# A change to a kernel

A Trainium2 kernel in raw Bass. Each change is traced through the code before it is run; then its result is given, and at the end why.

## The inputs

From the reference program:

~~~python
D_MODEL = 1024
BATCH = 1
SEQ = 1024
DEPTH = 2
SSM_WIDTH = D_MODEL // 2
SSM_GROUP = 16
SSM_GROUPS = SSM_WIDTH // SSM_GROUP
SSM_STATE = 64
DT_MIN = 1e-3
DT_MAX = 1e-1
N_HEADS = 8
QK_NOPE = 64
QK_ROPE = 32
QK_DIM = QK_NOPE + QK_ROPE
V_DIM = 64
Q_LORA = 256
KV_LORA = 128
ROPE_BASE = 10000.0
Q_BLOCK = 128
D_FF = -(-8 * D_MODEL // (3 * 256)) * 256
N_MOD = 6
EPS = 1e-6
IN_SIZES = (SSM_WIDTH, Q_LORA, KV_LORA, QK_ROPE, D_MODEL, D_MODEL)
IN_COLS = SSM_WIDTH + Q_LORA + KV_LORA + QK_ROPE + 2 * D_MODEL
kernel_name = "hybrid_s5_mla_adaln_trunk"
~~~

The reference program's inputs, by name, type and shape:

~~~text
x: float32 [1, 1024, 1024]
c: float32 [1, 1024]
positions: int32 [1, 1024]
w_ada: float32 [2, 1024, 6144]
b_ada: float32 [2, 6144]
norm1_g: float32 [2, 1024]
w_in: float32 [2, 1024, 2976]
ssm_a_re: float32 [2, 32, 64]
ssm_a_im: float32 [2, 32, 64]
ssm_log_dt: float32 [2, 32]
ssm_b_re: float32 [2, 32, 64, 16]
ssm_b_im: float32 [2, 32, 64, 16]
ssm_c_re: float32 [2, 32, 16, 64]
ssm_c_im: float32 [2, 32, 16, 64]
ssm_d: float32 [2, 512]
w_glu: float32 [2, 512, 512]
b_glu: float32 [2, 512]
w_a_out: float32 [2, 512, 1024]
q_norm_g: float32 [2, 256]
w_uq: float32 [2, 256, 768]
kv_norm_g: float32 [2, 128]
w_uk: float32 [2, 128, 512]
w_uv: float32 [2, 128, 512]
w_b_out: float32 [2, 512, 1024]
w_out: float32 [2, 1024, 1024]
norm2_g: float32 [2, 1024]
w_gate: float32 [2, 1024, 2816]
w_up: float32 [2, 1024, 2816]
w_down: float32 [2, 2816, 1024]
final_g: float32 [1024]
~~~

## The kernel

This version passes the check below. Parts that the changes do not touch are left out, as marked.

~~~python
from contextlib import ExitStack
import math
import numpy as np
import concourse.bass as bass
from concourse import mybir
from concourse.alu_op_type import AluOpType as ALU
ACT = mybir.ActivationFunctionType
F32 = mybir.dt.float32
F32R = mybir.dt.float32r
BF16 = mybir.dt.bfloat16
I32 = mybir.dt.int32
P = 128
# ... lines 13 to 26 left out
    def __init__(self, sem, per_layer, before=0):
        self.sem, self.per_layer, self.before = sem, per_layer, before
# ... lines 29 to 43 left out
def trunk(nc, x, c, positions, w_ada, b_ada, norm1_g, w_in, ssm_a_re, ssm_a_im, ssm_log_dt, ssm_b_re,
# ... lines 45 to 47 left out
    SEQ = x.shape[1]
# ... lines 49 to 59 left out
    CHUNKS = FT // 2
    SPLIT = (0, SSM, SSM + Q_LORA, SSM + Q_LORA + KV_LORA, SSM + Q_LORA + KV_LORA + QK_ROPE)
    assert (D, SEQ, SSM, G, N_STATE, M, Q_LORA, KV_LORA, HEADS) == (1024, 1024, 512, 32, 64, 16, 256, 128, 8)
    assert CH * M == P and FT % 2 == 0 and CHUNKS % 2 == 1
    U_U = 0
    U_GATE = 4
    U_CKV, U_CQ, U_KR = 20, 21, 23
    LATENTS = ((2,), (0, 1))
    LATENT_ORDER = (2, 0, 1)
    U_HEAD = 24
    U_GLU = 32
    U_MERGE = 34
    U_OUT = 42
    U_FFN = 50
    UNITS = U_FFN + 3 * FT
    assert UNITS % 2 == 0
    xs_dram = nc.dram_tensor("xs_scratch", (P, KT, SEQ), F32, kind="Internal").ap()
    gate_dram = nc.dram_tensor("gate_scratch", (2 * KT, P, SEQ), F32, kind="Internal").ap()
    u_dram = nc.dram_tensor("u_scratch", (P, G, CH, M), F32, kind="Internal").ap()
    ctx = ExitStack()
    with ctx:
        base = (nc.sbuf_base + 63) // 64 * 64
        where = [base]
        itemsize = {F32: 4, F32R: 4, BF16: 2, I32: 4}
        def sb(name, shape, dt=F32):
            size = itemsize[dt] * int(np.prod(shape[1:]))
            t = nc.alloc_sbuf_tensor_at(name, list(shape), dt, offset=where[0])
            where[0] += (size + 31) // 32 * 32
            assert where[0] <= nc.sbuf_usable_end, (name, where[0])
            return t
        ident = sb("ident", [P, P])
        ones_col = sb("ones_col", [P, 1])
        mean_col = sb("mean_col", [P, 1])
        eps_col = sb("eps_col", [P, 1])
        sgn = sb("sgn", [P, 1])
        nsgn = sb("nsgn", [P, 1])
        rope_sb = sb("rope_sb", [P, ROPE_ROWS])
        cols = sb("cols", [P, DEPTH, ROWS])
        pcol = sb("pcol", [P, ROWS])
        c_act = sb("c_act", [P, KT])
        mod = sb("mod", [P, 6, KT])
        a1 = sb("a1", [P, KT])
        a2 = sb("a2", [P, KT])
        std = sb("std", [P, 2, TT])
        rstd = sb("rstd", [P, 2, TT])
        neg_max = sb("neg_max", [P, 2])
        row_sum = sb("row_sum", [P, 2])
        row_inv = sb("row_inv", [P, 2])
        mask = sb("mask", [P, TT, SEQ], BF16)
        tq = sb("tq", [P, SEQ])
        tk = sb("tk", [P, SEQ])
        raw = sb("raw", [P, 2, 1024])
        whi = sb("whi", [P, 2, 1024], F32R)
        wlo = sb("wlo", [P, 2, 1024], F32R)
        b_st = sb("b_st", [P, G, M])
        b_sw = sb("b_sw", [P, G, M])
        c_raw = sb("c_raw", [P, 2, 4, P])
        a_raw = sb("a_raw", [G, 2, 2, N_STATE])
        d_raw = sb("d_raw", [G, CH, M])
        ldt = sb("ldt", [P, G])
        zero = where[0]
        K = 1024
        def place(kib):
            where[0] = zero + kib * K
        place(0)
        ada_raw = sb("ada_raw", [P, 2, 1024])
        ada_acc = sb("ada_acc", [P, 1024])
        place(12)
        latn_hi = sb("latn_hi", [P, 3, SEQ], F32R)
        k_hi = sb("k_hi", [P, 2, SEQ], F32R)
        place(128)
        latn_lo = sb("latn_lo", [P, 3, SEQ], F32R)
        k_lo = sb("k_lo", [P, 2, SEQ], F32R)
        place(32)
        h_hi = sb("h_hi", [P, KT, SEQ], F32R)
        h_lo = sb("h_lo", [P, KT, SEQ], F32R)
        x_sb = sb("x_sb", [P, KT, SEQ])
        place(96)
        uc = sb("uc", [P, G, CH, M])
        place(96)
        lat = sb("lat", [P, 3, SEQ])
        lat_sq = sb("lat_sq", [P, 3, SEQ])
        lat_rb = sb("lat_rb", [P, 2, SEQ])
        place(32)
        kr_t = sb("kr_t", [P, 2, SEQ])
        place(128)
        sq_sum = sb("sq_sum", [P, SEQ])
        place(128)
        gst = sb("gst", [P, 2, SEQ])
        t_ring = sb("t_ring", [P, 2, SEQ])
        rb = sb("rb", [P, SEQ])
        place(0)
        v_hi = sb("v_hi", [P, TT, P], F32R)
        v_lo = sb("v_lo", [P, TT, P], F32R)
        q_f = sb("q_f", [P, SEQ])
        place(32)
        q_hi = sb("q_hi", [P, 2, SEQ], F32R)
        q_lo = sb("q_lo", [P, 2, SEQ], F32R)
        probs = sb("probs", [P, 3, SEQ])
        pt_hi = sb("pt_hi", [P, 2, TT, 2 * P], F32R)
        pt_lo = sb("pt_lo", [P, 2, TT, 2 * P], F32R)
        pt_f = sb("pt_f", [P, 2, HALF])
        assert where[0] <= zero + 96 * K
        place(96)
        o_hi = sb("o_hi", [P, PAIRS, SEQ], F32R)
        o_lo = sb("o_lo", [P, PAIRS, SEQ], F32R)
        place(0)
        yc = sb("yc", [P, CH, SSM])
        be = sb("be", [P, 2, 4, CH, M])
        m_v2 = sb("m_v2", [P, 2, 4, CH, M])
        m_1 = sb("m_1", [P, 2, 4, CH, M])
        m_2 = sb("m_2", [P, 2, 4, CH, M])
        m_tmp = sb("m_tmp", [P, 2, 4, CH, M])
        mt_1 = sb("mt_1", [P, 2, 4, P])
        mt_2 = sb("mt_2", [P, 2, 4, P])
        toe = sb("toe", [P, 2, 4, P])
        toe_col = sb("toe_col", [P, 4, M])
        shift = sb("shift", [P, P + (CH - 1) * M])
        ub = sb("ub", [P, 2, 4, P])
        ut = sb("ut", [P, 2, 4, NC])
        rot_b = sb("rot_b", [P, 2, 4, NC])
        z_tmp = sb("z_tmp", [P, 3, 4, NC])
        g_sb = sb("g_sb", [P, 4, NC])
        pq = sb("pq", [P, 2, 4, NC + 1])
        powers = sb("powers", [P, 2, 3, G, 16])
        pw_s = sb("pw_s", [P, 2, G, CH + 1])
        pw_down = sb("pw_down", [P, 4, G, CH])
        assert where[0] <= zero + 96 * K
        place(128)
        c_st = sb("c_st", [P, G, M])
        c_sw = sb("c_sw", [P, G, M])
        c_n = sb("c_n", [P, G, M])
        bb = sb("bb", [P, G, M])
        bb_sw = sb("bb_sw", [P, G, M])
        d_t = sb("d_t", [P, G])
        a_t = sb("a_t", [P, 2, G])
        sm = sb("sm", [P, 20, G])
        trig = sb("trig", [P, 6, G])
        assert where[0] <= zero + 148 * K
        place(16)
        yt = sb("yt", [P, 4, SEQ])
        y_hi = sb("y_hi", [P, 4, SEQ], F32R)
        y_lo = sb("y_lo", [P, 4, SEQ], F32R)
        glu_s = sb("glu_s", [P, 2, SEQ])
        place(0)
        yg_hi = sb("yg_hi", [P, 4, SEQ], F32R)
        place(128)
        yg_lo = sb("yg_lo", [P, 4, SEQ], F32R)
        m_sum = sb("m_sum", [P, SEQ])
        place(16)
        gl = sb("gl", [P, 2, SEQ])
        m_ab = sb("m_ab", [P, 2, SEQ])
        mg_hi = sb("mg_hi", [P, KT, SEQ], F32R)
        mg_lo = sb("mg_lo", [P, KT, SEQ], F32R)
        place(0)
        hid_hi = sb("hid_hi", [P, 2, 2, SEQ], F32R)
        hid_lo = sb("hid_lo", [P, 2, 2, SEQ], F32R)
        place(128)
        silu = sb("silu", [P, 2, SEQ])
        place(32)
        x_in = sb("x_in", [P, TT, D])
        prow = sb("prow", [P, DEPTH, P])
        pos_i = sb("pos_i", [P, SEQ], I32)
        pos_f = sb("pos_f", [P, SEQ])
        posq_i = sb("posq_i", [P, TT], I32)
        posq_i2 = sb("posq_i2", [P, TT], I32)
        posq_f = sb("posq_f", [P, 2, TT])
# ... lines 227 to 231 left out
        place(12)
# ... lines 233 to 235 left out
        place(32)
# ... lines 237 to 242 left out
        def count(name, per_layer, before=0, credit=0):
# ... lines 244 to 250 left out
        w_lo_done = count("w_lo_done", UNITS, credit=1)
# ... lines 252 to 295 left out
        kr_done = count("kr_done", 3)
        kr_hi_done = count("kr_hi_done", 2)
        kr_ready = count("kr_ready", 2)
# ... lines 299 to 305 left out
        q_rot = count("q_rot", 2 * PAIRS)
        q_hi_done = count("q_hi_done", 2 * PAIRS)
# ... lines 308 to 362 left out
        def wait(eng, counter, l, n):
            eng.wait_ge(counter.sem, counter.at(l, n))
# ... lines 365 to 369 left out
        def unit_ready(eng, l, n, q=0):
            eng.wait_ge(w_lo_done.sem, w_lo_done.at(l, n + 1) + 2 * q)
# ... lines 372 to 380 left out
        PLAIN = [(lambda t: t, lambda t: t)]
        HEAD = head_pieces(None)
# ... lines 383 to 398 left out
        def split_lo(pool, l, n, q=0, pieces=PLAIN):
            s = n % 2
            pool.wait_ge(w_hi_done.sem, w_hi_done.at(l, n + 1) + 2 * q)
            for dst, src in pieces:
                last = pool.tensor_tensor(dst(wlo[:, s, :]), src(raw[:, s, :]), dst(whi[:, s, :].bitcast(F32)),
                                          ALU.subtract)
            last.then_inc(w_lo_done.sem, 1)
        def load_unit(sp, l, n, parts, q=0):
            s = n % 2
            sp.wait_ge(w_lo_done.sem, w_lo_done.at(l, max(n - 1, 0)) + 2 * q)
# ... lines 409 to 430 left out
        def _(sp):
# ... lines 432 to 457 left out
            with sp.Fori(0, DEPTH) as l:
# ... lines 459 to 503 left out
                with sp.Fori(0, PAIRS) as i:
                    for j in range(2):
                        uq = w_uq[l][:, bass.ds((2 * i + j) * QK_DIM, QK_DIM)].rearrange("(k p) n -> p k n", p=P)
                        pair_w = (w_uk, w_uv)[j][l][:, bass.ds(i * P, P)]
                        load_unit(sp, l, U_HEAD + j,
# ... lines 509 to 517 left out
                apart(sp)
                with sp.Fori(0, 4) as i:
                    for j in range(2):
                        sp.wait_ge(s5_pe.sem, s5_pe.at(l, j) + 2 * i)
                        src = u_dram[:, bass.ds((2 * i + j) * 4, 4)].rearrange("c g j m -> c g (j m)")
                        sp.dma_start(ub[:, j, :, :], src).then_inc(ub_loaded[j].sem, 16)
                apart(sp)
                with sp.Fori(0, 4) as i:
                    for j in range(2):
                        col = bass.ds((2 * i + j) * P, P)
                        dst = raw[:, j, :].rearrange("p (k n) -> p k n", k=8)
                        load_unit(sp, l, U_MERGE + j,
                                  [(dst[:, 0:4, :], w_a_out[l][:, col].rearrange("(k p) n -> p k n", p=P)),
                                   (dst[:, 4:8, :], w_b_out[l][:, col].rearrange("(k p) n -> p k n", p=P))], i)
                        if j == 0:
                            wait(sp, glu_mul, l, 4)
                            wait(sp, gst_spilled[0], l, 16 * KT)
                            wait(sp, gst_spilled[1], l, 16 * KT)
                        sp.wait_ge(mg_free.sem, mg_free.at(l, j) + 2 * i)
                        for side in range(2):
                            src = gate_dram[bass.ds(2 * i + (j + side * KT), 1)].rearrange("o p n -> (o p) n")
                            sp.dma_start(gl[:, side, :], src).then_inc(gl_loaded.sem, 16)
                apart(sp)
                with sp.Fori(0, 2) as i:
                    for j in range(4):
                        load_unit(sp, l, U_OUT + j, tile_unit(j, w_out[l], bass.ds((i * 4 + j) * P, P)), 2 * i)
                        if j == 1:
                            wait(sp, unit_used, l, U_OUT)
                        for k in ((), range(0, 4), (4, 5), (6, 7))[j]:
                            load_ada(1 - l, bass.ds(i * D, D), k, l, ada_used.at(l, 4 * KT + k - 1) + KT * i)
                def ffn_unit(n, w, col):
                    return tile_unit(n, w[l], col)
                def down_unit(n, rows, d):
                    src = w_down[l][rows, d * 4 * P:(d + 1) * 4 * P].rearrange("(k p) n -> k p n", p=P)
                    return [(raw[:, n % 2, k * 4 * P:(k + 1) * 4 * P], src[k]) for k in range(2)]
                for a in range(2):
                    for w_i, w in enumerate((w_gate, w_up)):
                        n = U_FFN + 2 * a + w_i
                        load_unit(sp, l, n, ffn_unit(n, w, slice(a * P, (a + 1) * P)))
                apart(sp)
                with sp.Fori(0, (CHUNKS - 1) // 2) as i:
                    for cc in range(2):
                        n = U_FFN + 4 + 6 * cc
                        for a in range(2):
                            for w_i, w in enumerate((w_gate, w_up)):
                                col = bass.ds((i * 4 + (2 + 2 * cc + a)) * P, P)
                                load_unit(sp, l, n + 2 * a + w_i, ffn_unit(n + 2 * a + w_i, w, col), 6 * i)
                        for d in range(2):
                            rows = bass.ds((i * 4 + 2 * cc) * P, 2 * P)
                            load_unit(sp, l, n + 4 + d, down_unit(n + 4 + d, rows, d), 6 * i)
                for d in range(2):
                    rows = slice((FT - 2) * P, FT * P)
                    load_unit(sp, l, UNITS - 2 + d, down_unit(d, rows, d))
            for t in range(TT):
                sp.wait_ge(fin_ev.sem, t + 1)
                sp.dma_start(out[0, t * P:(t + 1) * P, :], o_row[:, t % 2, :]).then_inc(out_done[t % 2].sem, 16)
            for s in out_done:
                sp.wait_ge(s.sem, 16 * (TT // 2))
        @block.gpsimd
        def _(pool):
            pool.memset(ident[:, :], 0.0).then_inc(pool_const.sem, 1)
            pool.wait_ge(pool_const.sem, 1)
            pool.affine_select(out=ident[:, :], in_=ident[:, :], compare_op=ALU.not_equal, fill=1.0, base=0,
                               pattern=[[-1, P]], channel_multiplier=1).then_inc(pool_const.sem, 1)
            def add_squares(l, occ, k):
                n = (KT - 1) * occ + k
                wait(pool, sq_ready, l, KT * occ + k + 1)
                if k > 1:
                    wait(pool, sq_added, l, n - 1)
                pool.tensor_tensor(sq_sum[:, :], t_ring[:, 0, :] if k == 1 else sq_sum[:, :], t_ring[:, k % 2, :],
                                   ALU.add).then_inc(sq_added.sem, 1)
            for k in range(1, KT):
                add_squares(0, 0, k)
            with pool.Fori(0, DEPTH) as l:
                for n in range(U_GATE):
                    split_lo(pool, l, n)
                apart(pool)
                with pool.Fori(0, 4) as i:
                    for j in range(4):
                        split_lo(pool, l, U_GATE + j, 2 * i)
# ... lines 598 to 605 stand in the diff
                            if last_pair:
                                split_lo(pool, l, U_GLU + tile // 3)
                            else:
                                split_lo(pool, l, U_HEAD + 2 + tile // 3, i, HEAD)
                        pool.wait_ge(pt_hi_done.sem, pt_hi_done.at(l, 2 * tile + 2) + 32 * i)
                        apart(pool)
                        at = (slice(None), tile // 2 % 2, slice(4, 8), slice((tile % 2) * P, (tile % 2 + 1) * P))
                        whole = pt_f[:, tile % 2, :].rearrange("p (k n) -> p k n", k=4)
                        pool.tensor_copy(pt_hi[at], whole).then_inc(pt_split.sem, 1)
                        pool.wait_ge(pt_split.sem, pt_split.at(l, tile + 1) + 16 * i)
                        pool.tensor_tensor(pt_lo[at], whole, pt_hi[at].bitcast(F32), ALU.subtract)\
                            .then_inc(pt_ready[1].sem, 1)
                apart(pool)
                with pool.Fori(0, PAIRS - 1) as i:
                    attention_pair(i, False)
                attention_pair(PAIRS - 1, True)
                wait(pool, s5_dve, l, S5_DVE_STEPS)
                apart(pool)
                with pool.Fori(0, 4) as i:
                    for j in range(2):
                        pool.wait_ge(toe_mm.sem, toe_mm.at(l, j - 1) + 2 * i)
                        grp = bass.ds((i * 2 + j) * 4, 4)
                        step = [9 * j]
                        def by_powers(v, powers):
                            return v[:, grp, powers].unsqueeze(3).broadcast_to([P, 4, CH, M])
                        def by_channels(v):
                            return v[:, grp, :].unsqueeze(2).broadcast_to([P, 4, CH, M])
                        def combine(dst, p_a, v_a, p_b, v_b, powers, op):
                            pool.wait_ge(mat_step.sem, mat_step.at(l, step[0]) + 18 * i)
                            pool.tensor_tensor(m_tmp[:, 0], by_powers(p_a, powers), by_channels(v_a), ALU.mult)\
                                .then_inc(mat_step.sem, 1)
                            pool.tensor_tensor(m_tmp[:, 1], by_powers(p_b, powers), by_channels(v_b), ALU.mult)\
                                .then_inc(mat_step.sem, 1)
                            pool.wait_ge(mat_step.sem, mat_step.at(l, step[0] + 2) + 18 * i)
                            pool.tensor_tensor(dst, m_tmp[:, 0], m_tmp[:, 1], op).then_inc(mat_step.sem, 1)
                            step[0] += 3
                        down = slice(0, CH)
                        re, im, nre, sim = (pw_down[:, t] for t in range(4))
                        combine(be[:, j, :, :, :], re, bb, sim, bb_sw, down, ALU.add)
                        combine(m_v2[:, j], nre, bb_sw, im, bb, down, ALU.add)
                        up = slice(1, CH + 1)
                        (re, im), (nre, sim) = ((t[:, 0], t[:, 1]) for t in (abar_powers, pw_s))
                        pool.wait_ge(s5_pe.sem, s5_pe.at(l, j) + 2 * i)
                        combine(m_1[:, j], nre, c_st, im, c_sw, up, ALU.subtract)
                apart(pool)
                with pool.Fori(0, 4) as i:
                    for j in range(2):
                        split_lo(pool, l, U_MERGE + j, i)
                split_lo(pool, l, U_OUT)
                split_lo(pool, l, U_OUT + 1)
                for n in range(KT):
                    split_lo(pool, l, U_OUT + n + 2)
                    if n:
                        add_squares(l, 1, n)
                apart(pool)
                with pool.Fori(0, CHUNKS - 1) as i:
                    for j in range(6):
                        split_lo(pool, l, U_FFN + 2 + j, 3 * i)
                for n in range(UNITS - 4, UNITS):
                    split_lo(pool, l, n)
                for k in range(1, KT):
                    add_squares(l, 2, k)
        @block.tensor
        def _(pe):
            pe.wait_ge(pool_const.sem, 2)
            pe.wait_ge(const_loaded.sem, 16 * CONSTS)
            for d in range(DEPTH):
                last = pe.transpose(ps[:, 0, d * P:d * P + ROWS], prow[0:ROWS, d, :], ident[0:ROWS, 0:ROWS])
            last.then_inc(cols_mm.sem, 1)
            pe.wait_ge(x_in_loaded.sem, 16 * TT)
            for k in range(KT):
                b = 2 + 2 * (k % 2)
                if k >= 2:
                    pe.wait_ge((xt_act, xt_dve)[k % 2].sem, k // 2)
                for t in range(TT):
                    last = pe.transpose(ps[:, b + t // 4, (t % 4) * P:(t % 4 + 1) * P],
                                        x_in[:, t, k * P:(k + 1) * P], ident[:, 0:P])
                last.then_inc(xt_mm.sem, 1)
            def mod_products():
                for n in range(KT):
# ... lines 686 to 704 left out
            with pe.Fori(0, DEPTH) as l:
# ... lines 706 to 765 left out
                even, odd = U_HEAD % 2, 1 - U_HEAD % 2
# ... lines 767 to 772 left out
                def even_queries(i, ahead):
                    unit_ready(pe, l, U_HEAD + 2 * ahead, i)
# ... lines 775 to 784 left out
                def attention_pair(i, last_pair):
                    def scores(g):
                        head = g // 8
# ... lines 788 to 791 left out
                        for t in range(2):
                            kk = slice(t * HALF, (t + 1) * HALF)
                            first = pe.matmul(ps[:, b + t, :], q_hi[:, head, q], k_hi[:, head, kk], start=True, stop=False)
                            if t == 0 and g in (0, 3):
                                first.then_inc(unit_used.sem, 1)
                            pe.matmul(ps[:, b + t, :], q_hi[:, head, q], k_lo[:, head, kk], start=False, stop=False)
                            last = pe.matmul(ps[:, b + t, :], q_lo[:, head, q], k_hi[:, head, kk], start=False, stop=True)
# ... lines 799 to 826 left out
                    def values():
                        unit_ready(pe, l, U_HEAD + 1, i)
# ... lines 829 to 867 left out
                wait(pe, kr_ready, l, 2)
# ... lines 869 to 1042 left out
        def _(act):
# ... lines 1044 to 1074 left out
            with act.Fori(0, DEPTH) as l:
# ... lines 1076 to 1121 left out
                split_hi(act, l, U_CKV + 4, 0, HEAD)
# ... lines 1123 to 1129 left out
                split_hi(act, l, U_HEAD + 1, 0, HEAD)
                wait(act, kr_done, l, 3)
                for head in range(2):
                    copy(k_hi[64:P, head, :], kr_t[64:P, 0, :]).then_inc(kr_hi_done.sem, 1)
                def even_queries_and_keys(i, ahead):
# ... lines 1135 to 1137 left out
                    for head in range(2):
                        copy(k_hi[0:64, head, :], pair(2, 64 * head, 64 * head + 64)).then_inc(k_hi_done.sem, 1)
                def attention_pair(i, last_pair):
# ... lines 1141 to 1146 left out
                    for g in range(18):
# ... lines 1148 to 1177 left out
                        if g in (1, 4):
                            if last_pair:
                                split_hi(act, l, U_GLU + g // 4)
                            else:
                                split_hi(act, l, U_HEAD + 2 + g // 4, i, HEAD)
# ... lines 1183 to 1290 left out
        def _(dve):
            def lo_of(out, value, hi):
                return dve.tensor_tensor(out, value, hi.bitcast(F32), ALU.subtract)
# ... lines 1294 to 1304 left out
            def ada_product(l, n, k, at_q=0):
# ... lines 1306 to 1310 left out
                else:
                    last = dve.scalar_tensor_tensor(ada_acc[:, :], ada_raw[:, s, :], c_act[:, k:k + 1], ada_acc[:, :],
                                                    ALU.mult, ALU.add)
                last.then_inc(ada_used.sem, 1)
            def modulation(l, n, at_q, dst, bias):
                dve.wait_ge(mod_mm.sem, mod_mm.at(l, n + 1) + at_q)
                apart(dve)
                dve.tensor_tensor(dst, ps[:, 7, 0:KT], bias, ALU.add).then_inc(mod_ready.sem, 1)
# ... lines 1319 to 1327 left out
            def reduce_angle(counted, src, tmp, dst):
                counted(dve.tensor_scalar(tmp, src, 1.0 / (2 * math.pi), ROUND, ALU.mult, ALU.add))
                counted(dve.tensor_scalar(tmp, tmp, ROUND, None, ALU.subtract))
                for part in TWO_PI_PARTS:
                    counted(dve.scalar_tensor_tensor(dst, tmp, -part, src, ALU.mult, ALU.add))
# ... lines 1333 to 1347 left out
            for m in range(2):
                for k in range(KT):
                    ada_product(-1, 4 * KT + m * KT + k, k)
                    if m == 0 and k % 2:
                        dve.wait_ge(xt_mm.sem, k + 1)
                        dve.tensor_copy(x_sb[:, k, :], pair(4)).then_inc(xt_dve.sem, 1)
                    if k % 2 == 0:
                        t = (m * KT + k) // 2
                        link(dve.tensor_scalar(mask_t[:, :], pos_f[:, :], posq_f[:, 0, t:t + 1], 65536.0,
                                               ALU.subtract, ALU.mult))
                        link(dve.scalar_tensor_tensor(mask_t[:, :], pos_lo[:, :], posq_f[:, 1, t:t + 1], mask_t[:, :],
                                                      ALU.subtract, ALU.add))
                        link(dve.tensor_scalar(mask[:, t, :], mask_t[:, :], 0.0, MASKED, ALU.is_gt, ALU.mult))
                modulation(-1, 4 + m, 0, mod[:, m, :], cols[:, 0, ROW_B_ADA + m * KT:ROW_B_ADA + (m + 1) * KT])
            dve.wait_ge(mod_ready.sem, 2)
            dve.scalar_tensor_tensor(a1[:, :], mod[:, 1, :], 1.0, cols[:, 0, ROW_N1:ROW_N1 + KT], ALU.add, ALU.mult)\
                .then_inc(a1_ready.sem, 1)
            dve.wait_ge(act_const.sem, 3)
            link(dve.tensor_tensor(ang_k[:, :], ang_k[:, :], ang_k[:, :], ALU.mult))
            link(dve.tensor_scalar(ang_k[:, :], ang_k[:, :], -2.0, 1.0, ALU.mult, ALU.add))
            link(dve.tensor_scalar(tq[:, :], ang_k[:, :], rope_sb[:, 1:2], rope_sb[:, 3:4], ALU.mult, ALU.add))
            link(dve.scalar_tensor_tensor(tq[:, :], sin_t[:, :], rope_sb[:, 2:3], tq[:, :], ALU.mult, ALU.add))
            link(dve.tensor_scalar(tk[:, :], ang_k[:, :], rope_sb[:, 4:5], None, ALU.mult))
            link(dve.scalar_tensor_tensor(tk[:, :], sin_t[:, :], rope_sb[:, 5:6], tk[:, :], ALU.mult, ALU.add))
            def norm(l, occ, gain):
                wait(dve, std_ready, l, occ + 1)
                dve.reciprocal(rstd[:, 0, :], std[:, 0, :]).then_inc(rstd_ready.sem, 1)
                wait(dve, rb_ready, l, occ + 1)
                def scaled(k):
                    if k >= 2:
                        wait(dve, h_ready, l, KT * occ + k - 1)
                    dve.scalar_tensor_tensor(t_ring[:, k % 2, :], x_sb[:, k, :], gain[:, k:k + 1], rb[:, :],
                                             ALU.mult, ALU.mult).then_inc(t_ready.sem, 1)
                scaled(0)
                for k in range(KT):
                    if k + 1 < KT:
                        scaled(k + 1)
                    wait(dve, h_hi_done, l, KT * occ + k + 1)
                    dve.scalar_tensor_tensor(h_lo[:, k, :], t_ring[:, k % 2, :], mod[:, 3 * occ, k:k + 1],
                                             h_hi[:, k, :].bitcast(F32), ALU.add, ALU.subtract).then_inc(h_ready.sem, 1)
            with dve.Fori(0, DEPTH) as l:
                dve.tensor_copy(pcol[:, :], cols[:, bass.ds(l, 1), :].rearrange("p o r -> p (o r)")).then_inc(pcol_ready.sem, 1)
                wait(dve, a1_ready, l, 0)
                wait(dve, pcol_ready, l, 1)
                norm(l, 0, a1)
                wait(dve, x_spilled, l, 16)
                for j in range(4, CH):
                    if j < CH - 1:
                        wait(dve, u_mm, l, j + 1)
                    else:
                        wait(dve, unit_used, l, U_GATE)
                    dve.tensor_copy(uc[:, :, j, :], ps[:, j, :].rearrange("p (g m) -> p g m", m=M)).then_inc(u_ev_dve.sem, 1)
                apart(dve)
                with dve.Fori(0, 4) as i:
                    for k in range(KT):
                        ada_product(l, k, k, KT * i)
                    modulation(l, 0, i, mod[:, bass.ds(i + 2, 1), :].rearrange("p o k -> p (o k)"),
                               pcol[:, bass.ds((i + 2) * KT, KT)])
                wait(dve, mod_ready, l, 4)
                dve.scalar_tensor_tensor(a2[:, :], mod[:, 4, :], 1.0, pcol[:, ROW_N2:ROW_N2 + KT], ALU.add, ALU.mult)\
                    .then_inc(a2_ready.sem, 1)
                for s in range(2):
                    wait(dve, gst_spilled[s], l, 16 * KT)
                def latent_rms(side):
                    wait(dve, lat_std, l, side + 1)
                    dve.reciprocal(rstd[:, side, :], std[:, side, :]).then_inc(lat_rstd.sem, 1)
                def latent(n):
                    a, side = LATENT_ORDER[n], (n + 1) // 2
                    wait(dve, lat_rb_ready, l, side + 1)
                    dve.scalar_tensor_tensor(lat[:, a, :], lat[:, a, :], pcol[:, ROW_QN + a:ROW_QN + a + 1],
                                             lat_rb[:, side, :], ALU.mult, ALU.mult).then_inc(lat_t.sem, 1)
                def latent_lo(n):
                    a = LATENT_ORDER[n]
                    wait(dve, lat_hi_done, l, n + 1)
                    lo_of(latn_lo[:, a, :], lat[:, a, :], latn_hi[:, a, :]).then_inc(lat_ready.sem, 1)
                latent_rms(0)
                latent(0)
                latent_rms(1)
                latent_lo(0)
                latent(1)
                latent(2)
                latent_lo(1)
                latent_lo(2)
# ... lines 1431 to 1441 stand in the diff
                def queries_lo(i, head, ahead=0):
                    dve.wait_ge(q_hi_done.sem, q_hi_done.at(l, 2 * ahead + head + 1) + 2 * i)
                    lo_of(q_lo[:, head, :], q_f[:, :], q_hi[:, head, :]).then_inc(q_ready.sem, 1)
                def keys_lo(i, ahead=0):
                    for head in range(2):
                        dve.wait_ge(k_hi_done.sem, k_hi_done.at(l, 2 * ahead + head + 1) + 2 * i)
                        lo_of(k_lo[0:64, head, :], pair(2, 64 * head, 64 * head + 64), k_hi[0:64, head, :])\
                            .then_inc(k_ready.sem, 1)
                def attention_pair(i, last_pair):
                    def head_output(m):
                        rows = slice(64 * (m // 2), 64 * (m // 2) + 64)
                        cols_ = slice((m % 2) * HALF, (m % 2 + 1) * HALF)
                        dve.wait_ge(o_hi_done.sem, o_hi_done.at(l, m + 1) + 4 * i)
                        lo_of(o_lo[rows, bass.ds(i, 1), cols_].rearrange("p o n -> p (o n)"), ps[rows, 6 + m % 2, :],
                              o_hi[rows, bass.ds(i, 1), cols_].rearrange("p o n -> p (o n)")).then_inc(o_ready.sem, 1)
                    for g in range(18):
                        if 1 <= g <= 16:
                            r = g - 1
                            dve.wait_ge(p_exp.sem, p_exp.at(l, r + 1) + 16 * i)
                            if r >= 2:
                                dve.wait_ge(p_ready.sem, p_ready.at(l, r - 1) + 16 * i)
                            dve.reciprocal(row_inv[:, r % 2:r % 2 + 1], row_sum[:, r % 2:r % 2 + 1]).then_inc(p_inv.sem, 1)
                        if g >= 2:
                            tile = g - 2
                            dve.wait_ge(pt_hi_done.sem, pt_hi_done.at(l, 2 * tile + 1) + 32 * i)
                            at = (slice(None), tile // 2 % 2, slice(0, 4), slice((tile % 2) * P, (tile % 2 + 1) * P))
                            lo_of(pt_lo[at], ps[:, 4, :].rearrange("p (k n) -> p k n", k=4), pt_hi[at])\
                                .then_inc(pt_ready[0].sem, 1)
                        if g < 16:
                            dve.wait_ge(s_mm.sem, s_mm.at(l, g + 1) + 16 * i)
                            apart(dve)
                            s = pair(2 * (g % 2))
                            dve.tensor_tensor_reduce(out=s, in0=s, in1=mask[:, g % TT, :], scale=1.0, scalar=3e38,
                                                     op0=ALU.add, op1=ALU.min, accum_out=neg_max[:, g % 2:g % 2 + 1])\
                                .then_inc(s_max.sem, 1)
                        if g == 0:
                            for t in range(2):
                                dve.wait_ge(v_hi_done.sem, v_hi_done.at(l, t + 1) + 2 * i)
                                lo_of(v_lo[:, 4 * t:4 * t + 4, :], ps[:, 4 + t, :].rearrange("p (k n) -> p k n", k=4),
                                      v_hi[:, 4 * t:4 * t + 4, :]).then_inc(v_ready.sem, 1)
                        if g == 2:
                            queries(i, 1)
                            queries_lo(i, 1)
                        if g == 17 and not last_pair:
                            queries(i, 0, 1)
                        if g >= 8 and g % 4 == 0:
                            head_output((g - 8) // 4)
                    if not last_pair:
                        queries_lo(i, 0, 1)
                        keys_lo(i, 1)
                    head_output(3)
                queries(0, 0)
                queries_lo(0, 0)
                keys_lo(0)
                apart(dve)
                with dve.Fori(0, PAIRS - 1) as i:
                    attention_pair(i, False)
                attention_pair(PAIRS - 1, True)
                n_s5 = [0]
                def s5(inst, linked=True):
                    inst.then_inc(s5_dve.sem, 1)
                    n_s5[0] += 1
                    if linked:
                        wait(dve, s5_dve, l, n_s5[0])
                wait(dve, s5_loaded, l, 16 * 14)
                wait(dve, s5_pe, l, 1)
                s5(dve.tensor_copy(a_t[:, :, :], ps[:, 0, 0:2 * G].rearrange("p (i g) -> p i g", i=2)), False)
                s5(dve.tensor_copy(d_t[:, :], ps[:, 0, 2 * G:3 * G]), False)
                s5(dve.tensor_copy(c_st[:, :, :], ps[:, 1, :].rearrange("p (g m) -> p g m", m=M)), False)
                s5(dve.tensor_copy(c_sw[:, :, :], ps[:, 2, :].rearrange("p (g m) -> p g m", m=M)))
                ar, ai = a_t[:, 0, :], a_t[:, 1, :]
                v = [sm[:, t, :] for t in range(S_SCI + 1)]
                wait(dve, s5_act, l, 1)
                s5(dve.tensor_tensor(v[S_AD], ar, v[S_DT], ALU.mult))
                s5(dve.tensor_scalar(v[S_AD8], v[S_AD], float(CH), None, ALU.mult))
                assert n_s5[0] == S5_EXP_READY
                s5(dve.tensor_tensor(v[0], ai, v[S_DT], ALU.mult))
                for a, factor in ((0, None), (2, float(CH)), (4, 16.0)):
                    if factor:
                        s5(dve.tensor_scalar(v[a], v[a - 2], factor, None, ALU.mult))
# ... lines 1522 to 1528 left out
                s5(dve.tensor_scalar(cosines, cosines, -2.0, 1.0, ALU.mult, ALU.add))
# ... lines 1530 to 1538 left out
                while m < 16:
# ... lines 1540 to 1544 left out
                    for part, (x_a, x_b), op in ((0, (0, 1), ALU.subtract), (1, (1, 0), ALU.add)):
# ... lines 1546 to 1558 left out
                s5(dve.tensor_scalar(v[S_NR], pw_re[:, :, 1], 1.0, None, ALU.subtract), False)
                s5(dve.tensor_tensor(v[S_T1], ar, ar, ALU.mult), False)
                s5(dve.tensor_tensor(v[S_T2], ai, ai, ALU.mult))
                s5(dve.tensor_tensor(v[S_T1], v[S_T1], v[S_T2], ALU.add))
                s5(dve.reciprocal(v[S_DEN], v[S_T1]))
                for dst, x_a, x_b, op in ((v[S_CR], v[S_NR], pw_im[:, :, 1], ALU.add),
                                          (v[S_CI], pw_im[:, :, 1], v[S_NR], ALU.subtract)):
# ... lines 1566 to 1571 left out
                for dst, x_a, x_b, op in ((bb, b_st, b_sw, ALU.add), (bb_sw, b_sw, b_st, ALU.subtract)):
# ... lines 1573 to 1580 left out
                with dve.Fori(0, 4) as i:
                    for j in range(2):
# ... lines 1583 to 1597 left out
                        for side, (x_a, x_b), op in ((0, (0, 1), ALU.subtract), (1, (1, 0), ALU.add)):
# ... lines 1599 to 1608 left out
                        rot(dve.tensor_tensor(m_2[:, j, :, :, :], by_step(t0), by_step(t1), ALU.subtract))
# ... lines 1610 to 1613 left out
                        rot(dve.tensor_tensor(t2, t0, t1, ALU.add))
                        for g in range(4):
                            rot(dve.tensor_tensor_scan(out=g_sb[:, g, :],
                                                       data0=sm[:, S_MAG8, bass.ds(first_group + g, 1)].broadcast_to([P, NC]),
                                                       data1=z_tmp[:, 2, g, :], initial=0.0, op0=ALU.mult, op1=ALU.add),
                                g == 3)
                        dve.wait_ge(toe_mm.sem, toe_mm.at(l, j + 1) + 2 * i)
                        for g in range(4):
                            last = dve.scalar_tensor_tensor(
                                toe[:, j, g, :].rearrange("p (j m) -> p j m", m=M),
                                ident[:, 0:P].rearrange("p (j m) -> p j m", m=M), d_t[:, bass.ds(first_group + g, 1)],
                                ps[:, 2, :].rearrange("p (j g m) -> p g j m", g=4, m=M)[:, g], ALU.mult, ALU.add)
# ... lines 1626 to 1630 left out
                for q in range(4):
                    wait(dve, y_hi_done, l, q + 1)
                    lo_of(y_lo[:, q, :], yt[:, q, :], y_hi[:, q, :]).then_inc(y_ready.sem, 1)
                for n in range(4):
# ... lines 1635 to 1637 left out
                    lo_of(yg_lo[:, n, :], glu_s[:, n % 2, :], yg_hi[:, n, :]).then_inc(yg_ready.sem, 1)
                apart(dve)
                with dve.Fori(0, 4) as i:
                    for j in range(2):
# ... lines 1642 to 1647 left out
                        dve.tensor_tensor(m_sum[:, :], m_ab[:, 0, :], m_ab[:, 1, :], ALU.add).then_inc(mg_step.sem, 1)
                        dve.wait_ge(mg_hi_done.sem, mg_hi_done.at(l, j + 1) + 2 * i)
                        tile = bass.ds(2 * i + j, 1)
                        lo_of(mg_lo[:, tile, :].rearrange("p o n -> p (o n)"), m_sum[:, :],
# ... lines 1652 to 1654 left out
                with dve.Fori(0, 2) as i:
                    for j in range(4):
# ... lines 1657 to 1659 left out
                        dve.scalar_tensor_tensor(x_tile, pair(2 * (j % 2)), mod[:, 2, tile], x_tile, ALU.mult, ALU.add)\
# ... lines 1661 to 1667 left out
                dve.scalar_tensor_tensor(a1[:, :], mod[:, 1, :], 1.0,
                                         cols[:, bass.ds(1 - l, 1), ROW_N1:ROW_N1 + KT].rearrange("p o k -> p (o k)"),
                                         ALU.add, ALU.mult).then_inc(a1_ready.sem, 1)
                wait(dve, a2_ready, l, 1)
                norm(l, 1, a2)
                def up_part(n, q, c_static, c_reg, buf):
                    for a in range(2):
# ... lines 1675 to 1678 left out
                        lo_of(hid_lo[:, buf, a, :], silu[:, a, :], hid_hi[:, buf, a, :]).then_inc(hid_ready.sem, 1)
                def down_part(n, q, c_static, c_reg):
                    for t in range(KT):
# ... lines 1682 to 1686 left out
                        dve.scalar_tensor_tensor(x_sb[:, t, :], pair(2 * (t % 2)), mod[:, 5, t:t + 1], x_sb[:, t, :],
                                                 ALU.mult, ALU.add).then_inc(dn_ev.sem, 1)
# ... lines 1689 to 1717 left out
~~~

## The check

Each version is built for the chip and then run in the instruction-level simulator with its race detector on. The run must end, and the outputs must be finite and agree with the reference within bounds. A version can fail by a data race, a semaphore race, a deadlock, NaN or inf, wrong values, a read of memory that it has not written, or a refusal by the build. The simulator fills memory that was never written with NaN and refuses most reads of bytes that still belong to an earlier tile. The race detector takes semaphore waits and drains, with what follows from them, as order. Queue order serves between TensorE's matmuls and transposes, except in the row-tile case below; on another engine it does not order a compute instruction's write after an earlier compute instruction's read, whatever the distance. It also counts as data races, when nothing orders them, two engines on one PSUM bank and 32-partition quadrant, reads included; two matmuls from different row tiles of one tiling mode into one bank and quadrant; and two Pool instructions in which different Q7 cores both read or both write the same 16 partitions, the cores being counted from each operand's start partition. A wait on an engine's compute instruction covers its earlier compute instructions. Most reads of SBUF or PSUM bytes last written under another tensor's name are refused, padding included.

## Change 1, to the kernel above

~~~diff
--- before.py
+++ after.py
@@ -598,8 +598,18 @@
                 for n in (U_CKV, U_CQ, U_CQ + 1):
                     split_lo(pool, l, n)
                 split_lo(pool, l, U_KR, 0, KR)
-                for j in range(2):
-                    split_lo(pool, l, U_HEAD + j, 0, HEAD)
+                split_lo(pool, l, U_HEAD, 0, HEAD)
+                wait(pool, w_lo_done, l, U_HEAD + 1)
+                wait(pool, kr_done, l, 2)
+                pool.tensor_tensor(kr_t[64:P, 0, :], kr_t[64:P, 0, :], kr_t[64:P, 1, :], ALU.add).then_inc(kr_done.sem, 1)
+                wait(pool, kr_done, l, 3)
+                split_lo(pool, l, U_HEAD + 1, 0, HEAD)
+                wait(pool, w_lo_done, l, U_HEAD + 2)
+                for head in range(2):
+                    wait(pool, kr_hi_done, l, head + 1)
+                    pool.tensor_tensor(k_lo[64:P, head, :], kr_t[64:P, 0, :], k_hi[64:P, head, :].bitcast(F32),
+                                       ALU.subtract).then_inc(kr_ready.sem, 1)
+                wait(pool, kr_ready, l, 2)
                 def attention_pair(i, last_pair):
                     for tile in range(16):
                         if tile in (0, 3):
@@ -1431,11 +1441,6 @@
                 wait(dve, unit_used, l, U_KR + 1)
                 dve.tensor_tensor(kr_t[64:P, 0, :], pair(6, 0, 64), tk[0:64, :], ALU.mult).then_inc(kr_done.sem, 1)
                 dve.tensor_tensor(kr_t[64:P, 1, :], pair(6, 64, P), tk[64:P, :], ALU.mult).then_inc(kr_done.sem, 1)
-                wait(dve, kr_done, l, 2)
-                dve.tensor_tensor(kr_t[64:P, 0, :], kr_t[64:P, 0, :], kr_t[64:P, 1, :], ALU.add).then_inc(kr_done.sem, 1)
-                for head in range(2):
-                    wait(dve, kr_hi_done, l, head + 1)
-                    lo_of(k_lo[64:P, head, :], kr_t[64:P, 0, :], k_hi[64:P, head, :]).then_inc(kr_ready.sem, 1)
                 def queries(i, head, ahead=0):
                     dve.wait_ge(q_mm.sem, q_mm.at(l, 2 * ahead + head + 1) + 2 * i)
                     dve.tensor_tensor(q_f[:, :], pair(6 * head), tq[:, :], ALU.mult).then_inc(q_rot.sem, 1)
~~~

### Trace

1. The hunks.
   - Pool, first part: the two-trip `split_lo` loop over `U_HEAD + j` is unrolled. After unit 24, Pool waits on `w_lo_done` and `kr_done` 2, adds `kr_t[64:P, 1]` into `kr_t[64:P, 0]` with the third `kr_done` increment, and waits for 3.
   - Pool, second part: `split_lo` of unit 25, a `w_lo_done` wait, two subtracts into `k_lo[64:P, head]` that increment `kr_ready`, and a wait for `kr_ready` 2.
   - DVE: the add, its wait, the two `kr_hi_done` waits and the two `lo_of` calls go. The two multiplies out of `pair(6, ...)` stay.

2. Operand legality. The add reads and writes `kr_t`, and the subtracts read `kr_t` and `k_hi` and write `k_lo`; all are SBUF. The Trainium skill (PSUM page) bars Pool from PSUM, and the multiplies that read `pair(6, ...)` remain on DVE. Every new operand starts at partition 64 with 64 rows of 1024 elements. The F32R output with a bitcast F32 input has the form of `split_lo`. Closed by `k_hi[64:P, head, :].bitcast(F32)`.

3. Counts, layer 0. `kr_done` goes 1, 2 on DVE, and Pool waits for 2 before its increment to 3. ACT's `wait(act, kr_done, l, 3)` can then be met only by Pool's add. Layer 1 gives 4, 5 and 6. `kr_hi_done` gets two ACT increments and Pool waits for 1 and 2. `kr_ready` gets two from Pool and `wait(pe, kr_ready, l, 2)` consumes them. These match `count("kr_done", 3)`, `count("kr_hi_done", 2)` and `count("kr_ready", 2)`. The moved third increment comes after a wait that covers both DVE increments, so no semaphore race is seen.

4. Does Pool wait in a cycle? `split_lo(U_HEAD)` raises the low count to 25 units before Pool waits on `kr_done` 2. DVE's multiplies need `unit_used` at 24 units, so PE must have consumed unit 23, whose low half was made earlier. Even if PE signals that on the first matmul of unit 24, unit 24 is ready by then. Loading unit 25 needs only 24 low halves. ACT executes `split_hi(act, l, U_HEAD + 1, 0, HEAD)` before it waits for `kr_done` 3, so Pool's later `split_lo` of unit 25 finds its high half. ACT then copies `k_hi`, which meets Pool's two waits. No cycle appears in the printed waits.

5. The Q7 cores. In a start-64 instruction, core 0 serves partitions 64 to 79; in a start-0 instruction, core 4 does. The GPSIMD page says consecutive Pool instructions are no barrier between cores.
   - Unit 24 to the add: `wait(pool, w_lo_done, l, U_HEAD + 1)`.
   - The add to unit 25: `wait(pool, kr_done, l, 3)`.
   - Unit 25 to the subtracts: `wait(pool, w_lo_done, l, U_HEAD + 2)`.
   - The subtracts to attention: `wait(pool, kr_ready, l, 2)`.
   
   The two subtracts share one mapping. All four boundaries close.

6. Data into the add. `kr_t[64:P, 0]` and `[64:P, 1]` are written under that name by DVE, and Pool waits for both. The first subtract reads the sum after Pool's own wait for 3, and `k_hi[64:P, head]` after the ACT copy. Nothing unwritten is read.

7. What lay under `k_lo`? From `place(128)`, `latn_lo` takes 12 KiB, so `k_lo` is 140 to 148 KiB. `gst` is 128 to 136, `t_ring` 136 to 144 and `rb` 144 to 148. Thus `k_lo[:, 0]` lies on `t_ring[:, 1]` and `k_lo[:, 1]` on `rb`. DVE's norm reads precede its second `kr_done` increment, and a wait on an engine's compute instruction covers its earlier compute instructions. ACT's `t_ring` reads precede `kr_hi_done`. Pool's own `add_squares` reads precede several Pool self-waits. The old contents are released.

8. What follows on `kr_t`? `place(32)` puts `kr_t` at 32 to 40 KiB: two rows of 4096 bytes. A later `place(32)` puts `q_hi`, also `[P, 2, SEQ]`, on exactly those bytes. `q_hi[:, 0]` is therefore `kr_t[:, 0]`, the buffer that both new subtracts read on partitions 64 to 127.

9. Which order kept `q_hi` off `kr_t` before? DVE read `kr_t` in both `lo_of` calls and then ran `queries(0, 0)`, whose multiply into `q_f` increments `q_rot`. The high query half is derived from `q_f`, since `queries_lo` waits for `q_hi_done` and subtracts `q_hi` from `q_f`. A waiter on `q_rot` was thus behind DVE's `kr_t` reads. The diff removes that link: `q_rot` now covers only the two multiplies, not Pool's subtracts.

10. Does another link replace it? ACT's printed wait is `kr_done` 3, which covers the add but not the subtracts, and then comes, likely, the `q_rot` chain. `kr_hi_done` runs from ACT to Pool, the wrong way. The remaining candidate is PE: `wait(pe, kr_ready, l, 2)`, if it stands before the first query matmul, gives Pool's subtracts, `kr_ready`, `q_mm`, `q_rot`, then the `q_hi` write. If `even_queries(0, 0)` is issued above that wait, no such chain exists.

11. The first call of `even_queries` is in left-out lines, so its place is not settled. The printed lines show that `even_queries` asks only for `unit_ready(pe, l, U_HEAD + 2 * ahead, i)`, unit 24, which Pool finishes before it begins on `kr_t`. The first need for `k_lo[64:P]` is in `scores`. A wait for it after all the definitions fits a position just before the pair loop as well as one before the queries.

12. Timing in the unfavourable order. Pool still has to split unit 25 after the add, then subtract 1024 elements twice. PE may meanwhile finish query 0 from unit 24, DVE multiplies it into `q_f`, and ACT, past its two `k_hi` copies, writes `q_hi[:, 0]`. Pool's read of `kr_t[64:P, 0]` for head 1 has nothing between it and that write. Trips 1 and 2 of the pair loop do not touch `kr_t`; layer 1 repeats the exposure once.

13. Other readers. PE reads `k_lo[64:P]` after `kr_ready` 2. `keys_lo(0)` writes only `k_lo[0:64]`, disjoint partitions. `q_lo` at 40 to 48 KiB is clear of `kr_t`. `q_f` at 8 to 12 KiB is too.

14. Weighing. The counts, the Q7 boundaries, operand legality and the release of `t_ring` and `rb` all close. The riskiest access is Pool's read of `kr_t[64:P, 0]` against ACT's write of the aliased `q_hi[:, 0]`. The link through DVE is removed, and the only possible replacement is a PE wait whose order against the first queries is not printed. The forecast leans to a data race there, with a pass if that wait precedes the query matmuls.

Verdict before the run: it fails with a data race (chance of passing: 45 in 100).

### Result

The version failed with a data race.

~~~text
RaceCondition: Single-core race (core 0)
WRITE(q_hi_100) without proper synchronization with prior op READ(kr_t_92) which is Activation instruction #115, but this WRITE is only synchronized with Activation instructions through #109.
Prior Instruction I-7268 : ACT Activation out=[dt.float32r@k_hi_82_set+132096:[[2048, 64], [1, 1024]]] in=[dt.float32@kr_t_92_set+131072:[[2048, 64], [1, 1024]], 0, 1, 0] func=ActivationFunctionType.Copy  update:S[kr_hi_done]++1
Current Instruction I-7274 : ACT Activation wait:S[q_rot]>=R[Activation_tmp_7271] out=[dt.float32r@q_hi_100_set:[[2048, 128], [1, 1024]]] in=[dt.float32@q_f_99_set:[[1024, 128], [1, 1024]], 0, 1, 0] func=ActivationFunctionType.Copy  update:S[q_hi_done]++1
~~~

## Trying a fix

The prior READ is ACT's own copy #115: offset 132096 is 64 × 2048 + 1024, so head 1 of `k_hi`, from `kr_t[64:P, 0]`. The current WRITE fills `q_hi[:, 0]`, the same bytes at 32 KiB. Its `q_rot` wait covers ACT only through #109, and queue order does not order a compute instruction's write after an earlier compute instruction's read on ACT. Steps 9 to 12 found the lost link but named Pool's reader. The deleted DVE `wait(dve, kr_hi_done, l, head + 1)` had put #115 before `queries(0, 0)`; PE's `kr_ready` wait evidently does not. DVE must wait for `kr_ready` 2 before `q_rot`: this covers Pool's two subtracts and, through Pool's `kr_hi_done` waits, both ACT copies. Waiting on `kr_hi_done` alone would leave Pool's reads exposed.

~~~diff
--- before.py
+++ after.py
@@ -1442,4 +1442,5 @@
                 dve.tensor_tensor(kr_t[64:P, 0, :], pair(6, 0, 64), tk[0:64, :], ALU.mult).then_inc(kr_done.sem, 1)
                 dve.tensor_tensor(kr_t[64:P, 1, :], pair(6, 64, P), tk[64:P, :], ALU.mult).then_inc(kr_done.sem, 1)
+                wait(dve, kr_ready, l, 2)
                 def queries(i, head, ahead=0):
                     dve.wait_ge(q_mm.sem, q_mm.at(l, 2 * ahead + head + 1) + 2 * i)
~~~

Both ACT copies and both Pool subtracts now precede `q_rot`, hence the `q_hi` write. No count changes. Pool needs only DVE's two earlier multiplies, ACT's split of unit 25 and ACT's copies, all before the new wait or independent of it, so a cycle is unlikely. The wait also puts layer 1's first `kr_done` increment after layer 0's third. The remaining risk is a second race at a left-out access, which seems small. Chance of passing: 90 in 100.

The patched version passed the check.

The run confirms that a DVE wait for `kr_ready` 2 closes the race and brings no deadlock in the simulator; the patched version was not run on a chip. The patch cures the fault and keeps the change's work on Pool. It gives up a possible overlap: the `q_f` multiply, which does not touch `kr_t`, now waits for Pool's subtracts. The try's "DVE must wait" is too strong: a wait for `kr_ready` 2 on ACT, between its two `k_hi` copies and the `q_hi` write, would order the same accesses; that was not run. The forecast's view of a cycle rested partly on ACT's left-out lines 1123 to 1129.

## Why change 1 failed

The check's rule decides the case: outside TensorE, queue order does not order a compute instruction's write after an earlier compute instruction's read. Before the change DVE carried the order from ACT back to ACT, between its two `kr_hi_done` waits and `q_rot`.

The message names a read and a later write of one engine; it shows what the check counts, not that this pair does harm on a chip. Pool's head-1 read races with the same write too: Pool makes it after waiting for the increment of #115, so an order from that read to the write would have covered #115, and nothing that Pool waits for there comes after the write. The Trainium skill's architecture page calls unsynchronised concurrent access to the same memory a real hazard; no version was run on a chip.

The trace in hindsight. The forecast of a data race was right. Steps 8 and 9 decided it: the shared `place(32)` bytes and the lost link through `q_rot`. The reported reader was missed, however. Step 10's "`kr_hi_done` runs from ACT to Pool, the wrong way" is true of Pool's read, but the step stops there: ACT's own two `kr_t` reads needed that increment carried back to ACT. Steps 12 and 14 name Pool's read, which by the same message races as well. Steps 10, 11 and 14 left PE's wait open because its place among the queries is left out. Step 11 goes beyond the print where it says that the printed lines show what `even_queries` "asks only for": lines 775 to 784, which follow its first line, are left out. The result settles it: a `kr_ready` wait ahead of the query product would have covered ACT's reads through Pool. The patched version keeps the shared bytes and puts a wait of that kind on DVE, ahead of `q_rot`.

To carry over. When a consumer moves to another engine and takes its semaphore waits along, check every buffer placed on the same bytes, including the producing engine's own earlier reads before its own later write, for order that those waits used to carry.
